# A change to a kernel

A Trainium2 kernel in raw Bass. Each change is traced through the code before it is run; then its result is given, and at the end why.

## The inputs

From the reference program:

~~~python
D_MODEL = 2048
BATCH = 1
SEQ = 256
DEPTH = 1
DEC_BATCH = 8
DEC_SEQ = 8
PAST_LEN = 2048
PAGE_SIZE = 128
N_META = 16
MIX_WIDTH = D_MODEL
GLA_WIDTH = MIX_WIDTH // 2
GLA_HEADS = 4
GLA_DV = GLA_WIDTH // GLA_HEADS
GLA_DK = GLA_DV // 2
GLA_KEY_WIDTH = GLA_HEADS * GLA_DK
GLA_RANK = 16
GLA_GATE_NORM = 16.0
GLA_CHUNK = 64
S5_WIDTH = MIX_WIDTH - GLA_WIDTH
S5_GROUP = 16
S5_GROUPS = S5_WIDTH // S5_GROUP
S5_STATE = 64
N_GROUPS = 4
EXPERTS_PER_GROUP = 8
N_EXPERTS = N_GROUPS * EXPERTS_PER_GROUP
EXPERT_HIDDEN = D_MODEL // 4
TOP_K = 2
EXPERT_BLOCK = 128
EPS = 1e-6
IN_COLS = 2 * GLA_KEY_WIDTH + 2 * GLA_WIDTH + GLA_RANK + S5_WIDTH
kernel_name = 'hymba_gla_s5_hmoe_step'
~~~

The reference program's inputs, by name, type and shape:

~~~text
x_prompt: float32 [1, 256, 2048]
x_sample: float32 [8, 8, 2048]
state_gla: float32 [1, 8, 4, 128, 256]
state_s5_re: float32 [1, 8, 64, 64]
state_s5_im: float32 [1, 8, 64, 64]
meta: float32 [16, 2048]
g_mix: float32 [1, 2048]
w_in: float32 [1, 2048, 4112]
w_gk2: float32 [1, 16, 512]
b_gk: float32 [1, 512]
g_gla: float32 [1, 4, 256]
lam_re: float32 [1, 64, 64]
lam_im: float32 [1, 64, 64]
log_dt: float32 [1, 64]
s5_b_re: float32 [1, 64, 64, 16]
s5_b_im: float32 [1, 64, 64, 16]
s5_c_re: float32 [1, 64, 16, 64]
s5_c_im: float32 [1, 64, 16, 64]
d_skip: float32 [1, 64, 16]
w_glu: float32 [1, 1024, 1024]
b_glu: float32 [1, 1024]
w_out: float32 [1, 2048, 2048]
g_ffn: float32 [1, 2048]
w_rg: float32 [1, 2048, 4]
b_rg: float32 [1, 4]
w_re: float32 [1, 4, 2048, 8]
b_re: float32 [1, 4, 8]
w_gate: float32 [1, 32, 2048, 512]
w_up: float32 [1, 32, 2048, 512]
w_down: float32 [1, 32, 512, 2048]
g_final: float32 [2048]
~~~

## The kernel

This version passes the check below. Parts that the changes do not touch are left out, as marked.

~~~python
import math
from contextlib import ExitStack
import concourse.bass as bass
from concourse import mybir
F32 = mybir.dt.float32
I32 = mybir.dt.int32
U32 = mybir.dt.uint32
BF16 = mybir.dt.bfloat16
ALU = mybir.AluOpType
ACT = mybir.ActivationFunctionType
AX = mybir.AxisListType
D = 2048
# ... lines 13 to 17 left out
TO = SEQ + NS
XT_ROWS = T // 3
XW = 256
H, DK, DV = 4, 128, 256
# ... lines 22 to 24 left out
LC = 4
NCK, NPC, NCO, MC = T // LC, NPRE // LC, TO // LC, N_META // LC
NB = NJ // 4
CL = 32
NCP = (NPRE + CL - 1) // CL
PADT = NCP * CL - NPRE
NCS = NS // CL
NCH = NCP + NCS
SPC = CL // DSEQ
NG, EPG, NE, HID = 4, 8, 32, 512
CAP = 32
EPR = 4
SLOTS = EPR * CAP
NA = 2 * TO
NOVF = (NA - 1) // (CAP + 1)
NROUND = NE // EPR
# ... lines 41 to 43 left out
EPS = 1e-6
# ... lines 45 to 50 left out
NO_ROW = 4096
ARENA = 53188
TILES = ([("u", c) for c in range(8)] + [("a", 0)] + [("q", h) for h in range(4)] + [("k", h) for h in range(4)]
         + [("v", m) for m in range(8)] + [("r", m) for m in range(2)] + [("gk", h) for h in range(4)]
         + [("r", m) for m in range(2, 8)] + [("glu", c) for c in range(8)])
TIDX = {t: i for i, t in enumerate(TILES)}
# ... lines 57 to 74 left out
    def sync(self):
        if self.n:
            self.eng.wait_ge(self.sem, self.n)
class Region:
    def __init__(self, arena, start, size):
        self.arena, self.at, self.end = arena, start, start + size
# ... lines 81 to 94 left out
def build(nc, A):
    ctx = ExitStack()
    with ctx:
        def sem(name):
            return ctx.enter_context(nc.semaphore(name))
        arena = ctx.enter_context(nc.sbuf_tensor("arena", [128, ARENA], F32))
        ps = ctx.enter_context(nc.psum_tensor("ps", [128, 8, 512], F32))
        SIZE_A, SIZE_B, SIZE_C, SIZE_D = 24576, 8192, 5120, 12288
# ... lines 103 to 122 left out
        rT = ra.take(8, TO)
# ... lines 124 to 141 left out
        o_all = Region(arena, at_u, 2688).take(NCH - 1, DV)
# ... lines 143 to 146 left out
        Psel = r.take(3, SLOTS)
# ... lines 148 to 151 left out
        fold, slotL = r.take(128), r.take(128)
# ... lines 153 to 156 left out
        xcol, wrow, wq, rowf, rowc = r.take(1), r.take(1), r.take(1), r.take(1), r.take(1)
# ... lines 158 to 162 left out
        GUs = r.take(HID)
        Hs = r.take(4, CAP)
        HT = r.take(4, CAP)
# ... lines 166 to 168 left out
        mixT = Region(arena, at_c, SIZE_C).take(16, TO)
# ... lines 170 to 173 left out
        row_scale, tok = r.take(128), r.take(3, 2)
# ... lines 175 to 196 left out
        S = r.take(H, DV)
# ... lines 198 to 218 left out
        ident = r.take(128)
# ... lines 220 to 254 left out
        ssum = r.take(16)
# ... lines 256 to 331 left out
        st_added = sem("st_added")
        o_sqrt = sem("o_sqrt")
        o_rstd = sem("o_rstd")
        o_scaled = sem("o_scaled")
        o_turned = sem("o_turned")
        mix_gla = sem("mix_gla")
# ... lines 338 to 360 left out
        weights_used = sem("weights_used")
# ... lines 362 to 368 left out
        gu_copied = sem("gu_copied")
        gu_turned = sem("gu_turned")
        silu_ready = sem("silu_ready")
        hid_ready = sem("hid_ready")
# ... lines 373 to 378 left out
        last_added = sem("last_added")
# ... lines 380 to 382 left out
        fin_ss = [sem(f"fin_ss{t}") for t in range(3)]
        fin_rstd = [sem(f"fin_rstd{t}") for t in range(3)]
# ... lines 385 to 388 left out
        wq_ready = sem("wq_ready")
        rowf_ready = sem("rowf_ready")
# ... lines 391 to 398 left out
        XB = (2, 3, 5, 6)
        OB = ((0, 1, 4), (5, 6, 4))
        FB = (5, 7)
        TR = [128, 128, 64]
# ... lines 403 to 408 left out
        def st_count(c):
            return 2 * min(c, NCP) + 2 * SPC * max(c - NCP, 0)
# ... lines 411 to 415 left out
        def gate_up(i):
            return ps[:, 1, 256 * (i % 2):256 * (i % 2) + 256].rearrange("p (k x t) -> p k x t", k=4, x=2)
# ... lines 418 to 421 left out
        def _(sp):
# ... lines 423 to 426 left out
            def load_chunk(n):
                kind, i = CHUNKS[n]
                if n >= 2:
# ... lines 430 to 432 left out
                    else:
                        sp.wait_ge(proj_done, TIDX[(k0, 2 * i0 + 1)] + 1)
                if kind == "glu":
                    src, dst = w_glu[:, :, 256 * i:256 * i + 256], ring[n % 2][:, 0:2048]
                elif kind == "out":
                    src, dst = w_out[:, :, 256 * i:256 * i + 256], ring[n % 2]
                else:
                    c0 = COL0[kind] + 256 * i
                    src, dst = w_in[:, :, c0:c0 + 256], ring[n % 2]
# ... lines 442 to 446 left out
                sp.dma_start(dst.rearrange("p (k n) -> p k n", n=256), src).then_inc(ring_loaded[n % 2], 16)
# ... lines 448 to 479 left out
            for n in range(2, CIDX[("out", 2)]):
# ... lines 481 to 486 left out
                if n == CIDX[("glu", 2)]:
                    sp.wait_ge(proj_done, TIDX[("glu", 0)])
# ... lines 489 to 491 left out
            def expert_weights(e, first, pieces, fine=False):
                step = 1 if fine else 2
                for j in pieces[::step]:
                    if j < 8:
                        name, at = ("w_gate", "w_up")[j // 2 % 2], 2 * (j // 4) + j % 2
                        src, used = A[name][0].rearrange("e (p k) n -> e p (k n)", k=KT), 4 * (j // 4) + 2 * (j % 2) + 2
                    else:
                        src, at, used = A["w_down"][0].rearrange("e (p k) n -> e p (k n)", k=4), j - 8, j + 1
                    if not fine:
                        used += 2 if j < 8 else 1
                    if first is not None:
                        sp.wait_ge(weights_used, 12 * first + (used - 12))
# ... lines 504 to 506 left out
            sp.wait_ge(st_added, 2 * st_count(NCH))
# ... lines 508 to 511 left out
            def store_rows(c):
                cols = slice(256 * c, 256 * c + 256)
                sp.wait_ge(h_added, 3 * c + 2)
                sp.dma_start(hn_rows[0:SEQ, cols].rearrange("(t p) d -> p t d", p=128), hrow[:, 0:2, cols]).then_inc(hn_stored, 16)
                sp.wait_ge(h_added, 3 * c + 3)
                sp.dma_start(hn_rows[SEQ:TO, cols], hrow[0:NS, 2, cols]).then_inc(hn_stored, 16)
            for i in range(2, 8):
                load_chunk(CIDX[("out", i)])
                if i == 2:
                    sp.wait_ge(mix_gla, 2 * (NCH - 1))
# ... lines 522 to 570 left out
            for t in range(3):
                sp.wait_ge(fin_ready, t + 1)
                sp.dma_start(outs[t], hn[0:TR[t], t, :]).then_inc(y_stored, 16)
            sp.wait_ge(y_scattered, 32)
        @block.gpsimd
        def _(pool):
# ... lines 577 to 585 left out
            keep(ident, [[1, 128]], 0, -1).then_inc(ident_made, 1)
# ... lines 587 to 698 left out
            def cols(tab, a, b):
# ... lines 700 to 752 left out
            for r_, name in enumerate(("re", "im")):
                pool.dma_start(A[f"new_s5_{name}_prompt"].rearrange("l b (j g) p -> (l b j) (g p)", g=2),
                               hlT[0:NJ, 3 * r_, :]).then_inc(stores, 16)
                dst = A[f"new_s5_{name}_sample"].rearrange("l b (j g) p -> (l b j) (g p)", g=2)
                for m in range(2):
                    pool.dma_start(dst[128 * m:128 * m + 128, :], hlT[:, 3 * r_ + 1 + m, :]).then_inc(stores, 16)
            pool.wait_ge(st_added, 2 * st_count(NCH))
# ... lines 760 to 812 left out
            for x in range(4):
                pool.dma_start(gfinX[CAP * x:CAP * x + CAP], A["g_final"][512 * x:512 * x + 512]
                               .rearrange("(a d) -> a d", a=1).broadcast_to([CAP, 512])).then_inc(gains_loaded, 16)
# ... lines 816 to 841 left out
        def _(act):
# ... lines 843 to 849 left out
            def load_table(func):
                st.sync()
                st(sc.activation(warm, ident[0:1, 0:1], func))
# ... lines 853 to 865 left out
            def root(t):
                act.wait_ge(xn_rstd, 2 * t + 1)
                sc.activation(xss[0:XT_ROWS, t:t + 1], xss[0:XT_ROWS, t:t + 1], ACT.Sqrt).then_inc(xn_sqrt, 1)
# ... lines 869 to 916 left out
            def read_y(c):
                act.wait_ge(h_used, c + 1)
                for q in range(4):
                    for i in range(LC):
                        at = zT[32 * q:32 * q + 32, c, i:TO:LC]
                        y = sc.activation(at, ps[32 * i:32 * i + 32, YB[c % 2], NCO * q:NCO * q + NCO], ACT.Copy)
                y.then_inc(y_read, 1)
            def evacuate(p):
# ... lines 925 to 937 left out
                elif kind in "qkv":
# ... lines 939 to 944 left out
                    if kind == "v":
                        h_, dst = i // 2, vT[:, i % 2].rearrange("p c (h i) -> p c h i", i=CL)
                    else:
                        h_, dst = i, kT
# ... lines 949 to 958 left out
                elif kind == "r":
                    sc.activation(rT[:, i, :], src[:, 0:TO], ACT.Silu).then_inc(proj_read, 1)
# ... lines 961 to 964 left out
            def gates():
                act.wait_ge(rotated, 2 * NB)
                act.wait_ge(proj_read, TIDX[("gk", 3)] + 1)
# ... lines 968 to 981 left out
            def copy_v(c):
                act.wait_ge(front_done, c + 1)
                if c >= 2:
                    act.wait_ge(st_done, st_count(c - 1))
                sc.activation(Vn[c % 2], ps[:, 4, 0:DV], ACT.Copy).then_inc(v_copied, 1)
            def read_o(c):
                if c >= 1:
                    act.wait_ge(o_done, c)
                    st(sc.activation(junk, ps[:, 6, 0:DV], ACT.Square, accum_out=gss[:, c - 1:c]))
                    sc.activation(o_all[:, c - 1, :], ps[:, 6, 0:DV], ACT.Copy).then_inc(o_read, 1)
            def scale_o(chunks):
                for c in chunks:
                    sc.activation(o_all[:, c, :], o_all[:, c, :], ACT.Copy, scale=gss[:, 16 + c:17 + c]).then_inc(o_scaled, 1)
            for p in range(len(TILES)):
# ... lines 996 to 1018 left out
                if TILES[p] == ("glu", 5):
                    act.wait_ge(o_sqrt, 1)
                    sc.activation(gss[:, 0:NCH - 1], gss[:, 0:NCH - 1], ACT.Sqrt).then_inc(o_sqrt, 1)
# ... lines 1022 to 1037 left out
            for i in range(8):
                for t in range(3):
# ... lines 1040 to 1042 left out
                    sc.activation(hjunk[0:TR[t]], hrow[0:TR[t], t, 256 * i:256 * i + 256], ACT.Square,
                                  accum_out=ssp[0:TR[t], t, i:i + 1]).then_inc(h_ss, 1)
# ... lines 1045 to 1050 left out
            sc.activation(hss[:, 0:3], hss[:, 0:3], ACT.Sqrt).then_inc(h_rstd, 1)
# ... lines 1052 to 1055 left out
            for i in range(2):
                act.wait_ge(ex_in, i + 1)
                x_ = (x4.rearrange("p t g -> p (t g)"), x1.rearrange("p t g -> p (t g)"))[i]
                sc.activation(x_, x_, ACT.Exp).then_inc(ex_out, 1)
            def expert(m, i, inputs, last=False, ending=False):
                n = EPR * m + i
                if isinstance(n, int) and n == 0:
                    act.wait_ge(small_done, 1)
                act.wait_ge(gu_turned, n + 1)
                sc.activation(Hs, gate_up(i)[:, :, 0, :], ACT.Silu).then_inc(silu_ready, 1)
                if last:
                    return
                first = isinstance(m, int) and m == 0
                if first and i == 0:
                    return
                act.wait_ge(weights_used, 12 * (n + 1))
                if ending:
                    sc.activation(Os3[0:64], ps[0:64, 6, :], ACT.Copy).then_inc(out_a, 2)
                    return
                if not first:
                    act.wait_ge(sc_done, 6 * m)
                for i_ in (0, 1) if first and i == 1 else (i,):
                    for x in range(2):
                        sc.activation(Os[CAP * i_:CAP * i_ + CAP, 512 * x:512 * x + 512],
                                      ps[CAP * x:CAP * x + CAP, 6 + i_ % 2, :], ACT.Copy).then_inc(out_a, 1)
# ... lines 1081 to 1090 left out
            expert(0, 2, None)
            expert(0, 3, 1)
            n_over = act.value_load(novf[0:1, 0:1], min_val=0, max_val=NOP)
            with act.Fori(1, NROUND - 1) as m:
                expert(m, 0, None)
                expert(m, 1, None)
                expert(m, 2, None)
                expert(m, 3, m + 1)
            with act.If(n_over > 0):
                with act.Fori(0, NOP) as o:
                    expert(o + (NROUND - 1), 0, o + (NROUND - 1))
                    for i in range(1, EPR):
                        expert(o + (NROUND - 1), i, None)
                act.nop()
            def token_root(t):
                act.wait_ge(last_added, 2 * (t + 1))
                sc.activation(hn[0:TR[t], t, :], hrow[0:TR[t], t, :], ACT.Square, accum_out=ssum[0:TR[t], 8 + t:9 + t])\
                  .then_inc(fin_rstd[t], 1)
                act.wait_ge(fin_ss[t], 1)
                sc.activation(ssum[0:TR[t], 8 + t:9 + t], ssum[0:TR[t], 8 + t:9 + t], ACT.Sqrt).then_inc(fin_rstd[t], 1)
            m_last = n_over + (NROUND - 1)
            expert(m_last, 0, m_last)
            copy_gains((0, 1, 2, 3))
            expert(m_last, 1, None)
            expert(m_last, 2, None, False, True)
            load_table(ACT.Sqrt)
# ... lines 1117 to 1126 stand in the diff
            act.wait_ge(yq_root, 1)
            sc.activation(ssq[:, 1:2], ssq[:, 1:2], ACT.Sqrt).then_inc(yq_root, 1)
        @block.vector
        def _(dve):
            ve = nc.vector
            st = Steps(dve, dve_steps)
            def mean(t):
                v = xss[0:XT_ROWS, t:t + 1]
                dve.wait_ge(xn_sq, t + 1)
                ve.tensor_scalar(v, v, 1.0 / D, EPS, ALU.mult, ALU.add).then_inc(xn_rstd, 1)
# ... lines 1137 to 1139 left out
            def part(n):
                t, g = n // 4, n % 4
                dve.wait_ge(xn_turned, n + 1)
                ve.tensor_tensor(xnT[:, 4 * g:4 * g + 4, XT_ROWS * t:XT_ROWS * t + XT_ROWS],
                                 ps[:, XB[n % 4], 0:4 * XT_ROWS].rearrange("p (k t) -> p k t", k=4),
# ... lines 1145 to 1235 left out
            def kernel_blocks(c):
# ... lines 1237 to 1250 left out
                for i in range(1, 3):
                    for i_ in range(i):
                        at = 32 * (3 - i + i_)
# ... lines 1254 to 1324 left out
            dve.wait_ge(proj_read, TIDX[("gk", 3)] + 1)
# ... lines 1326 to 1352 left out
            ve.tensor_tensor(bp, bc(lastp, 2, CL), bp, ALU.subtract).then_inc(gate_b, 1)
# ... lines 1354 to 1359 left out
            def front(c):
# ... lines 1361 to 1365 left out
                if c >= 1:
                    dve.wait_ge(st_done, st_count(c))
# ... lines 1368 to 1379 left out
            def add_states(c, which=None):
                sample = c >= NCP
                for s_ in which or range(SPC if sample else 1):
                    dve.wait_ge(st_done, st_count(c) + (4 * (s_ // 2) + 3 + s_ % 2 if sample else 2))
                    for h_ in range(H):
                        b_, at = state_bank(c, s_, h_)
                        if sample:
                            dst = sstate[c - NCP][:, s_, h_]
                            dcol = eb[:, c, h_, DSEQ * s_ + DSEQ - 1:DSEQ * s_ + DSEQ]
                        else:
                            dst, dcol = S[:, h_], eb[:, c, h_, CL - 1:CL]
                        if c == 0 and h_ == 0:
                            dve.wait_ge(masks_made, 3)
                        if h_ == 0 and c >= 1:
                            dve.wait_ge(st_added, 2 * st_count(c))
                        ve.scalar_tensor_tensor(out=dst, in0=dst, scalar=dcol, in1=ps[:, b_, at:at + DV], op0=ALU.mult,
                                                op1=ALU.add).then_inc(st_added, 1)
            def gate_s5(c):
                dve.wait_ge(proj_read, TIDX[("glu", c)] + 1)
                dve.wait_ge(z_ready, 1)
                ve.tensor_tensor(mixT[:, 8 + c, :], glu_t[c % 2], zT[:, c, :], ALU.mult).then_inc(mix_s5, 1)
            for c in range(NCH - 1):
# ... lines 1402 to 1404 left out
                if kind == "glu":
                    gate_s5(i)
                    m = slice(2 * i, 2 * i + 2)
                    st(ve.tensor_tensor(rT[:, m], rT[:, m], bc(ggla[:, m].unsqueeze(2), 2, TO), ALU.mult))
            front(NCH - 1)
            add_states(NCH - 1, range(2))
            dve.wait_ge(o_read, NCH - 1)
            g10 = gss[:, 0:NCH - 1]
            ve.tensor_scalar(g10, g10, 1.0 / DV, EPS, ALU.mult, ALU.add).then_inc(o_sqrt, 1)
            gate_s5(4)
# ... lines 1415 to 1430 stand in the diff
                    dve.wait_ge(wout_done, 3 * i + t + 1)
                    if t < 2:
                        d_ = hrow[:, t, 256 * i:256 * i + 256]
                        ve.tensor_tensor(d_, d_, ps[:, OB[i % 2][t], 0:256], ALU.add).then_inc(h_added, 1)
                    else:
# ... lines 1436 to 1442 left out
            for t in range(3):
                st(ve.tensor_reduce(hss[0:TR[t], t:t + 1], ssp[0:TR[t], t, :], AX.X, ALU.add))
            st.sync()
            ve.tensor_scalar(hss[:, 0:3], hss[:, 0:3], 1.0 / D, EPS, ALU.mult, ALU.add).then_inc(h_rstd, 1)
# ... lines 1447 to 1449 left out
            ve.reciprocal(tok[:, :, 1], hss[:, 0:3]).then_inc(h_rstd, 1)
# ... lines 1451 to 1523 left out
            ve.tensor_scalar(rowid, ps[:, 1, 0:1], -1.0, float(NO_ROW), ALU.mult, ALU.add).then_inc(row_known, 1)
# ... lines 1525 to 1562 left out
            def spread_copies():
                for i, dst in enumerate((slotB, ewtB)):
                    dve.wait_ge(spread_done, i + 1)
                    ve.tensor_copy(dst, ps[:, 4 + 2 * i:6 + 2 * i, 0:TO]).then_inc(spread_copied, 1)
            def way_back(m, column=slotp):
# ... lines 1568 to 1572 left out
                else:
                    dve.wait_ge(whalf, m)
                    ve.tensor_scalar(slotp, slotp, float(SLOTS), None, ALU.add).then_inc(wstep, 1)
# ... lines 1576 to 1582 left out
            def add_part(m, i, last=False):
                t, j = i // 2, i % 2
                b_ = 4 - 2 * j
                dve.wait_ge(sc_done, 6 * m + i + (7 if last else 1))
                d_ = hrow[0:TR[t], t, 1024 * j:1024 * j + 1024]
                ve.tensor_tensor(d_, d_, ps[0:TR[t], b_:b_ + 2, :].rearrange("p b c -> p (b c)"), ALU.add)\
                    .then_inc(last_added if last else sc_added, 1)
            def expert(m, i, inputs, ahead=None, sel=None, column=slotp, ending=False):
                n, first = EPR * m + i, isinstance(m, int) and m == 0
# ... lines 1592 to 1596 left out
                if back:
                    if ahead is not None:
                        name_row(ahead)
                    add_part(m - 1, 0)
                    add_part(m - 1, 1)
                if ending:
                    for x in range(4):
# ... lines 1604 to 1612 stand in the diff
                    add_part(m - 1, 2)
                    add_part(m - 1, 3)
                if i and inputs is not None:
                    x_parts(inputs)
                dve.wait_ge(silu_ready, n + 1)
                ve.tensor_tensor(HT, Hs, gate_up(i)[:, :, 1, :], ALU.mult)\
                    .then_inc(hid_ready, 1)
# ... lines 1620 to 1625 stand in the diff
                    way_back(m, column)
                elif sel is not None and not start:
                    select(sel)
                if start:
                    return
# ... lines 1631 to 1636 stand in the diff
                for i_ in (0, 1) if late else (i,):
                    for x in range(2, 4):
                        ve.tensor_copy(Os[CAP * i_:CAP * i_ + CAP, 512 * x:512 * x + 512],
                                       ps[CAP * x:CAP * x + CAP, 6 + i_ % 2, :]).then_inc(out_b, 1)
                if late:
# ... lines 1642 to 1644 left out
            def name_row(m):
                dve.wait_ge(rows_named, m + 1)
                ve.tensor_scalar(row_scale, ident, ps[:, 3, 1:2], None, ALU.mult)
                ve.tensor_scalar(rowid, ps[:, 3, 0:1], -1.0, float(NO_ROW), ALU.mult, ALU.add).then_inc(row_known, 1)
# ... lines 1649 to 1651 left out
            def x_parts(m, to=xT):
# ... lines 1653 to 1657 left out
                for i in range(4):
# ... lines 1659 to 1661 left out
                    ve.tensor_tensor(to[:, 4 * i:4 * i + 4], ps[:, 2 + i % 2, :].rearrange("p (k t) -> p k t", k=4),
                                     bc(gT[:, 4 * i:4 * i + 4].unsqueeze(2), 2, SLOTS), ALU.mult)\
                      .then_inc((xT_a, xT_b)[i % 2], 1)
            def select(m):
                dve.wait_ge(p_ready, 3 * m)
                ve.tensor_scalar(slot, slot, float(SLOTS), None, ALU.add).then_inc(p_step, 1)
                dve.wait_ge(p_step, m)
                for t in range(3):
                    ve.tensor_scalar(Psel[:, t], slot, destf[:, t, 0:1], None, ALU.is_equal).then_inc(p_half, 1)
                dve.wait_ge(p_half, 3 * m + 3)
                for t in range(3):
                    ve.scalar_tensor_tensor(out=Psel[:, t], in0=slot, scalar=destf[:, t, 1:2], in1=Psel[:, t],
                                            op0=ALU.is_equal, op1=ALU.add).then_inc(p_ready, 1)
            expert(0, 0, 0, None, 1)
            expert(0, 1, None, 1)
            expert(0, 2, None)
            expert(0, 3, 1, None, 2)
            dve.wait_ge(hn_ready, 3)
            n_over = dve.value_load(novf[0:1, 0:1], min_val=0, max_val=NOP)
            with dve.Fori(1, NROUND - 1) as m:
                expert(m, 0, None, m + 1)
                expert(m, 1, None)
                expert(m, 2, None)
                expert(m, 3, m + 1, None, m + 2)
            dve.wait_ge(whalf, NROUND - 1)
            st(ve.tensor_scalar(slotp, slotp, float(SLOTS), None, ALU.add))
            st.sync()
            with dve.If(n_over > 0):
                with dve.Fori(0, NOP) as o:
                    expert(o + (NROUND - 1), 0, o + NROUND, None, o + (NROUND + 1))
# ... lines 1692 to 1702 stand in the diff
                ve.scalar_tensor_tensor(out=hn[rr, t, :], in0=hrow[rr, t, :], scalar=ssum[rr, 12 + t:13 + t],
                                        in1=gfin[rr], op0=ALU.mult, op1=ALU.mult).then_inc(fin_ready, 1)
            m_last = n_over + (NROUND - 1)
            dve.wait_ge(rconst, 2)
            expert(m_last, 0, None, None, None, slotq)
            dve.wait_ge(wsel_ready, m_last + 1)
            ve.tensor_reduce(wrow, Wsel, AX.X, ALU.add).then_inc(wrow_ready, 1)
            ve.scalar_tensor_tensor(out=Wh, in0=slotB, scalar=slot3, in1=ewtB, op0=ALU.is_equal, op1=ALU.mult)\
                .then_inc(whalf, 1)
            dve.wait_ge(whalf, m_last + 2)
            ve.tensor_tensor(Wsel3, Wh[:, 0], Wh[:, 1], ALU.add).then_inc(wsel_ready, 1)
            expert(m_last, 1, None)
            dve.wait_ge(p_ready, 3 * (m_last + 2))
            for t in range(3):
                ve.tensor_scalar(Psel[:, t], slotL, destf[:, t, 0:1], None, ALU.is_equal).then_inc(p_half, 1)
            dve.wait_ge(p_half, 3 * (m_last + 3))
            for t in range(3):
                ve.scalar_tensor_tensor(out=Psel[:, t], in0=slotL, scalar=destf[:, t, 1:2], in1=Psel[:, t],
                                        op0=ALU.is_equal, op1=ALU.add).then_inc(p_ready, 1)
            expert(m_last, 2, None, None, None, slotp, True)
            n = EPR * m_last + (EPR - 1)
# ... lines 1724 to 1731 stand in the diff
            dve.wait_ge(rowf_ready, 1)
            ve.tensor_tensor(rowf, rowf, xcol, ALU.add).then_inc(rowf_ready, 1)
            dve.wait_ge(rowf_ready, 2)
            ve.tensor_copy(row_p, rowf).then_inc(rows_ready, 1)
            ve.tensor_scalar(rowc, rowf, 4.0 * SEQ, 4.0 * NO_ROW, ALU.is_lt, ALU.mult).then_inc(rowf_ready, 1)
            dve.wait_ge(rowf_ready, 3)
# ... lines 1738 to 1749 stand in the diff
            ve.scalar_tensor_tensor(out=yq, in0=ps[:, 7, :], scalar=wq, in1=hsel, op0=ALU.mult, op1=ALU.add)\
                .then_inc(yq_ready, 1)
            dve.wait_ge(yq_folded, 1)
            ve.tensor_scalar(ssq[:, 1:2], ps[:, 1, 2:3], 1.0 / D, EPS, ALU.mult, ALU.add).then_inc(yq_root, 1)
            dve.wait_ge(yq_root, 2)
# ... lines 1755 to 1761 left out
        def _(pe):
# ... lines 1763 to 1765 left out
            for r_ in range(2):
                te.transpose(ps[:, 4, NJ * r_:NJ * r_ + NJ], lam_ld[:, r_, :], ident[0:NJ, 0:NJ])
            pe.wait_ge(ldt_spread, 1)
            te.transpose(ps[:, 4, 2 * NJ:3 * NJ], ldt_x.rearrange("j g p -> j (g p)"), ident[0:NJ, 0:NJ]).then_inc(prm_turned, 1)
            def repeat_turns(count):
                for k in range(count):
                    te.transpose(ps[:, 7, 0:XT_ROWS], xr[:, 1, k % KT:D:KT], ident[0:XT_ROWS, 0:XT_ROWS])
# ... lines 1773 to 1822 left out
            def s5_in(c):
# ... lines 1824 to 1826 left out
                te.transpose(ps[:, YB[c % 2], TO:TO + 128], KT_, ident).then_inc(pad_turned, 1)
# ... lines 1828 to 1850 left out
            def gla_front(c):
# ... lines 1852 to 1860 left out
                if c > NCP:
                    pe.wait_ge(st_added, 2 * st_count(c))
# ... lines 1863 to 1867 left out
            def gla_back(c):
# ... lines 1869 to 1873 left out
                if c >= 1:
                    pe.wait_ge(st_added, 2 * st_count(c))
# ... lines 1876 to 1879 left out
                if c:
                    te.matmul(ps[:, 6, 0:DV], PTm[c % 2], Vn[c % 2], start=True, stop=False, skip_group_check=True)
                    for s_ in range(SPC if sample else 1):
                        for h_ in range(H):
                            rows = slice(CL * h_, CL * h_ + CL)
                            lhs = qexp[:, h_, s_, :] if sample else qT[:, c, h_, :]
                            rhs = sstate[c - NCP][:, s_, h_] if sample else S[:, h_]
                            last = s_ == (SPC if sample else 1) - 1
                            mm = te.matmul(ps[rows, 6, 0:DV], lhs, rhs, start=False, stop=last, skip_group_check=True)
# ... lines 1889 to 1891 left out
                else:
                    pe.wait_ge(st_done, st_count(c) + 1)
                    states(c, 0, (2, 3)).then_inc(st_done, 1)
            def states(c, s_, heads):
                for h_ in heads:
                    rows = slice(CL * h_, CL * h_ + CL)
                    b_, at = state_bank(c, s_, h_)
                    mm = te.matmul(ps[:, b_, at:at + DV], Kexp[rows, s_, :], Vn[c % 2][rows], start=True, stop=True)
                return mm
            def sample_states(c, s_):
                if s_:
                    pe.wait_ge(st_added, 2 * st_count(c) + 2 * H)
                n = st_count(c) + 2 * s_
                states(c, s_, (0, 1)).then_inc(st_done, 1)
                states(c, s_ + 1, (0, 1)).then_inc(st_done, 1)
                pe.wait_ge(st_done, n + 1)
# ... lines 1908 to 1914 stand in the diff
                    if GLA_BACK[c] == h_:
                        gla_back(c)
                    if GLA_FRONT[c] == h_:
                        gla_front(c)
            for p, (kind, i) in enumerate(TILES):
# ... lines 1920 to 1926 left out
                n = CIDX[(kind, i // 2)] if kind in ("u", "q", "k", "v", "r", "glu") else None
                if n is not None and n >= 1 and i % 2 == 0:
                    pe.wait_ge(ring_loaded[n % 2], 16 * (n // 2 + 1))
                if kind == "glu" and i == 0:
# ... lines 1931 to 1933 left out
                kt = 8 if kind == "glu" else 1 if kind == "gk" else KT
                if kind == "gk":
                    pe.wait_ge(proj_read, TIDX[("a", 0)] + 1)
                for k in range(kt):
# ... lines 1938 to 1954 left out
                    else:
                        w = ring[n % 2][:, 0:256 * kt].rearrange("p (k n) -> p k n", n=256)[:, k, 128 * (i % 2):128 * (i % 2) + 128]
                        x = zT[:, k, :] if kind == "glu" else xnT[:, k, N_META:T] if kind in "qr" else xnT[:, k, :]
                        o = out if kind not in ("q", "r", "glu") else out[:, 0:TO]
                        mm = te.matmul(o, w, x, start=(k == 0), stop=(k == kt - 1))
                    if p == 0 and k % 4 == 3 and k < 15:
                        mm.then_inc(raw_read, 1)
# ... lines 1962 to 1976 stand in the diff
                te.transpose(ps[0:NJ, 2 + r_, 0:128], hl[:, r_, 0, :], ident)
                for m in range(2):
                    mm = te.transpose(ps[:, 2 + r_, 128 + 128 * m:256 + 128 * m],
                                      hl[:, r_, 1 + 4 * m:5 + 4 * m, :].rearrange("p s j -> p (s j)"), ident)
                mm.then_inc(hl_turned, 1)
            def turn_h(i):
# ... lines 1983 to 1987 left out
                for k in range(2):
                    for t in range(2):
                        te.transpose(ps[:, 2 + k, 128 * t:128 * t + 128],
                                     hrow[:, t, 256 * i + 128 * k:256 * i + 128 * k + 128], ident)
                pe.wait_ge(h_added, 3 * i + 3)
                for k in range(2):
                    te.transpose(ps[:, 2 + k, SEQ:TO], hrow[0:NS, 2, 256 * i + 128 * k:256 * i + 128 * k + 128],
                                 ident[0:NS, 0:NS]).then_inc(hn_turned, 1)
            def logits(i):
                pe.wait_ge(wr_ready, 2)
                pe.wait_ge(hnT_ready, 2 * i + 2)
                for k in range(2):
                    mm = te.matmul(ps[64 * k:64 * k + NL, 7, 0:TO], Wr[:, 2 * i + k, :], hT[i % 2][:, k, :],
# ... lines 2001 to 2007 stand in the diff
                w = ring[n % 2].rearrange("p (k n) -> p k n", n=256)
                for t in range(3):
                    if t == 2 and i:
# ... lines 2011 to 2024 stand in the diff
                    if i and t == 1:
                        logits(i - 1)
            def stay_busy(count, cols=512):
                for k in range(count):
                    te.matmul(ps[:, 5, 0:cols], ident, hrow[:, k % 2, 0:cols], start=True, stop=True)
# ... lines 2030 to 2034 left out
            for t in range(3):
                mm = te.transpose(ps[0:TR[t], 4, NL * t:NL * t + NL], logT[:, 0, 128 * t:128 * t + TR[t]], ident[0:NL, 0:NL])
# ... lines 2037 to 2039 left out
            for t in range(4):
                for t2 in range(min(t + 1, 3)):
                    mm = te.matmul(ps[:, 4, NE * t:NE * t + NE], (tri16 if t2 == t else ones16)[0:TR[t2]], M01[0:TR[t2], t2, :],
# ... lines 2043 to 2101 left out
            def add_back(m, i):
                t, j = i // 2, i % 2
                if i == 0:
                    pe.wait_ge(out_a, 2 * EPR * (m + 1))
                    pe.wait_ge(out_b, 2 * EPR * (m + 1))
# ... lines 2107 to 2113 left out
            def add_back_pair(m, i):
                t, j = i // 2, i % 2
                if i == 0:
                    pe.wait_ge(gfin_ready, 4)
                    pe.wait_ge(sc_added, 6 * m)
                    pe.wait_ge(out_a, 2 * EPR * m + 4)
                    pe.wait_ge(out_b, 2 * EPR * m + 4)
                    pe.wait_ge(wsel_ready, m + 1)
                elif t == 1:
                    pe.wait_ge(sc_added, 6 * m + i - 1)
                for x in range(2):
                    mm = te.matmul(ps[0:TR[t], 4 - 2 * j + x, :], Wsel[0:2 * CAP, 128 * t:128 * t + TR[t]],
                                   Os[0:2 * CAP, 1024 * j + 512 * x:1024 * j + 512 * x + 512], start=True, stop=True)
                mm.then_inc(sc_done, 1)
            def add_back_third(m, i):
                t, j = i // 2, i % 2
                if i == 0:
                    pe.wait_ge(out_a, 2 * EPR * m + 6)
                    pe.wait_ge(out_b, 2 * EPR * m + 6)
# ... lines 2133 to 2135 left out
                else:
                    pe.wait_ge(last_added, i - 1)
                for x in range(2):
                    g = slice(CAP * (2 * j + x), CAP * (2 * j + x) + CAP)
                    mm = te.matmul(ps[0:TR[t], 4 - 2 * j + x, :], Wsel3[g, 128 * t:128 * t + TR[t]], Os3[g, :],
                                   start=True, stop=True)
                mm.then_inc(sc_done, 1)
            def take_rows(m):
                pe.wait_ge(p_ready, 3 * (m + 3))
                for t in range(3):
                    te.matmul(ps[:, 1, 0:1], Psel[0:TR[t], t, :], tok[0:TR[t], t, 0:1], start=(t == 0), stop=(t == 2))
                pe.wait_ge(wrow_ready, 1)
                pe.wait_ge(rconst, 2)
                te.matmul(ps[:, 1, 1:2], fold[SLOTS - CAP:SLOTS, :], wrow[SLOTS - CAP:SLOTS], start=True, stop=True)\
                  .then_inc(rows_named, 1)
                pe.wait_ge(last_added, 6)
                for t in range(3):
                    for x in range(4):
                        mm = te.matmul(ps[CAP * x:CAP * x + CAP, 6, :], Psel[0:TR[t], t, CAP * x:CAP * x + CAP],
                                       hrow[0:TR[t], t, 512 * x:512 * x + 512], start=(t == 0), stop=(t == 2))
                mm.then_inc(hsel_done, 1)
            def spread_gains(quarters):
                pe.wait_ge(gains_loaded, 7 * 16)
                for x in quarters:
                    if x >= 2:
                        pe.wait_ge(gfin_ready, x - 1)
                    te.matmul(ps[:, 2 + x % 2, :], ones[CAP * x:CAP * x + 1, :], gfinX[CAP * x:CAP * x + 1, :],
                              start=True, stop=True).then_inc(gains_spread, 1)
            def expert(m, i, inputs, ahead=None, turned=None, over=False, ending=False):
                n, first = EPR * m + i, isinstance(m, int) and m == 0
# ... lines 2166 to 2169 left out
                last = ending and i == EPR - 1
# ... lines 2171 to 2176 left out
                    pe.wait_ge(xT_a, 2 * rows + 2)
                    pe.wait_ge(xT_b, 2 * rows + 2)
                for q in range(4):
                    if start:
                        pe.wait_ge((xT_a, xT_b)[q % 2], q // 2 + 1)
# ... lines 2182 to 2189 stand in the diff
                    elif last or late or (first and i == 2 and q == 1):
                        loads = (3 if q == 1 else 2) if last else n
                        pe.wait_ge(piece_loaded[2 * q - 1], 16 * loads)
                        pe.wait_ge(piece_loaded[2 * q + 1], 16 * loads)
                    for k in range(2):
                        if ending and i == 2 and q == 3 and k == 1:
                            pe.wait_ge(sc_added, 6 * m + 4)
                        for x in range(4):
                            up, at = x // 2, 2 * k + x % 2
                            mm = te.matmul(ps[CAP * x:CAP * x + CAP, 0, :], xt[:, 4 * q + at, CAP * i:CAP * i + CAP],
                                           (next_first[up] if late and q == 0 else wpiece[4 * (q // 2) + 2 * up + q % 2])
                                           [:, HID * at:HID * at + HID],
                                           start=(q == 0 and k == 0), stop=(q == 3 and k == 1))
                        if k == 1:
                            mm.then_inc(weights_used, 2)
# ... lines 2205 to 2211 left out
                            pe.wait_ge(row_known, ahead + 1)
                        add_back(m - 1, 1)
                    if ending and i == 1 and q in (1, 2):
                        pe.wait_ge(sc_added, 6 * m)
                        spread_gains((2 * q - 2, 2 * q - 1))
# ... lines 2217 to 2225 stand in the diff
                elif i and inputs is not None:
                    turn_rows(inputs)
                pe.wait_ge(gu_copied, n + 1)
                if start:
                    pe.wait_ge(rconst, 2)
                for k in range(4):
                    at = 256 * (i % 2) + 2 * CAP * k
# ... lines 2233 to 2238 stand in the diff
                pe.wait_ge(hid_ready, n + 1)
                if first and i == 2:
                    pe.wait_ge(spread_copied, 2)
                if not first or i >= 2:
                    pe.wait_ge(out_a, 2 * (n - 1))
                    pe.wait_ge(out_b, 2 * (n - 1))
                for k in range(4):
                    if k % 2 == 0:
                        pe.wait_ge(piece_loaded[8 + k], 16 * (n + 1))
                    elif last or (late and k == 3):
                        pe.wait_ge(piece_loaded[8 + k], 32 if last and k == 3 else 16)
                    for x in range(4):
                        mm = te.matmul(ps[CAP * x:CAP * x + CAP, 6 + i % 2, :], HT[:, k, :],
# ... lines 2252 to 2257 stand in the diff
            expert(0, 0, 0)
            expert(0, 1, None, 1)
            expert(0, 2, None)
            expert(0, 3, 1)
            pe.wait_ge(small_done, 1)
            n_over = pe.value_load(novf[0:1, 0:1], min_val=0, max_val=NOP)
            with pe.Fori(1, NROUND - 1) as m:
                expert(m, 0, None, m + 1)
                expert(m, 1, None)
                expert(m, 2, None)
                expert(m, 3, m + 1)
            with pe.If(n_over > 0):
                with pe.Fori(0, NOP) as o:
                    for i in range(EPR):
                        expert(o + (NROUND - 1), i, None, None, o + NROUND, True)
                pe.nop()
            for i in range(EPR):
                expert(n_over + (NROUND - 1), i, None, None, NROUND - 1, False, True)
            pe.wait_ge(yq_ss, 1)
            te.matmul(ps[:, 1, 2:3], fold, ssq[:, 0:1], start=True, stop=True).then_inc(yq_folded, 1)
# ... lines 2278 to 2299 left out
~~~

## The check

Each version is built for the chip and then run in the instruction-level simulator with its race detector on. The run must end, and the outputs must be finite and agree with the reference within bounds. A version can fail by a data race, a semaphore race, a deadlock, NaN or inf, wrong values, a read of memory that it has not written, or a refusal by the build. The simulator fills memory that was never written with NaN and refuses most reads of bytes that still belong to an earlier tile.

## Change 1, to the kernel above

~~~diff
--- before.py
+++ after.py
@@ -1117,10 +1117,10 @@
             for t in range(3):
                 token_root(t)
             load_table(ACT.Silu)
+            expert(m_last, 3, None, True)
+            load_table(ACT.Sqrt)
             act.wait_ge(hsel_done, 1)
             sc.activation(hsel, ps[:, 6, :], ACT.Copy).then_inc(hsel_copied, 1)
-            expert(m_last, 3, None, True)
-            load_table(ACT.Sqrt)
             act.wait_ge(yq_ready, 1)
             act.wait_ge(sc_done, 6 * m_last + 12)
             sc.activation(Os[:, 0:512], yq, ACT.Square, accum_out=ssq[:, 0:1]).then_inc(yq_ss, 1)
@@ -1415,16 +1415,19 @@
             dve.wait_ge(o_sqrt, 2)
             ve.reciprocal(gss[:, 16:16 + NCH - 1], g10).then_inc(o_rstd, 1)
             add_states(NCH - 1, range(2, SPC))
-            for i in range(5, 8):
-                gate_s5(i)
-            st.sync()
-            for c in range(NCH - 1):
-                for hf in range(2):
-                    n = 2 * c + hf
-                    dve.wait_ge(o_turned, n + 1)
-                    dst = mixT[:, hf:8:2, CL * c:CL * c + CL]
-                    ve.tensor_tensor(dst, ps[:, XB[n % 4], 0:128].rearrange("p (h i) -> p h i", i=CL),
-                                     rT[:, hf:8:2, CL * c:CL * c + CL], ALU.mult).then_inc(mix_gla, 1)
+            def mix_o(chunks):
+                for c in chunks:
+                    at, cols = 256 * (c % 2), slice(CL * c, CL * c + CL)
+                    dve.wait_ge(o_turned, 10 if c == 4 else 4 * (c // 2) + 4)
+                    ve.tensor_tensor(mixT[:, 0:8, cols].rearrange("p (h f) i -> p f h i", f=2),
+                                     ps[:, 2 + c // 2, at:at + 256].rearrange("p (f h i) -> p f h i", f=2, i=CL),
+                                     rT[:, 0:8, cols].rearrange("p (h f) i -> p f h i", f=2), ALU.mult).then_inc(mix_gla, 2)
+            gate_s5(5)
+            gate_s5(6)
+            st.sync()
+            mix_o(range(5))
+            gate_s5(7)
+            mix_o(range(5, NCH - 1))
             dve.wait_ge(res_loaded, 48)
             for i in range(8):
                 for t in range(3):
@@ -1604,9 +1607,6 @@
                         add_part(m, x)
                 dve.wait_ge(weights_used, 12 * n + 8)
                 ve.tensor_copy(GUs, ps[:, 0, :]).then_inc(gu_copied, 1)
-                if ending:
-                    add_part(m, 4)
-                    add_part(m, 5)
                 if start:
                     select(sel)
                 if back:
@@ -1620,6 +1620,8 @@
                 if back:
                     add_part(m - 1, 4)
                     add_part(m - 1, 5)
+                if ending:
+                    add_part(m, 4)
                 if late:
                     to_diagonals()
                 elif back:
@@ -1631,6 +1633,7 @@
                 dve.wait_ge(weights_used, 12 * (n + 1))
                 if ending:
                     ve.tensor_copy(Os3[64:128], ps[64:128, 6, :]).then_inc(out_b, 2)
+                    add_part(m, 5)
                     return
                 if not first:
                     dve.wait_ge(sc_done, 6 * m)
@@ -1692,11 +1695,13 @@
                     for i in range(1, EPR):
                         expert(o + (NROUND - 1), i, None)
                 dve.nop()
+            def last_mean(t):
+                x_ = ssum[0:TR[t], 8 + t:9 + t]
+                dve.wait_ge(fin_rstd[t], 1)
+                ve.tensor_scalar(x_, x_, 1.0 / D, EPS, ALU.mult, ALU.add).then_inc(fin_ss[t], 1)
             def last_norm(t):
                 rr = slice(0, TR[t])
                 x_ = ssum[rr, 8 + t:9 + t]
-                dve.wait_ge(fin_rstd[t], 1)
-                ve.tensor_scalar(x_, x_, 1.0 / D, EPS, ALU.mult, ALU.add).then_inc(fin_ss[t], 1)
                 dve.wait_ge(fin_rstd[t], 2)
                 ve.reciprocal(ssum[rr, 12 + t:13 + t], x_).then_inc(fin_ss[t], 1)
                 dve.wait_ge(fin_ss[t], 2)
@@ -1724,8 +1729,17 @@
             for x in range(6):
                 add_part(m_last, x, True)
             dve.wait_ge(gfin_ready, 4)
+            last_mean(0)
             last_norm(0)
+            last_mean(1)
+            last_mean(2)
+            dve.wait_ge(weights_used, 12 * n + 8)
+            ve.tensor_copy(GUs, ps[:, 0, :]).then_inc(gu_copied, 1)
             last_norm(1)
+            dve.wait_ge(silu_ready, n + 1)
+            ve.tensor_tensor(HT, Hs, gate_up(EPR - 1)[:, :, 1, :], ALU.mult)\
+                .then_inc(hid_ready, 1)
+            last_norm(2)
             dve.wait_ge(rows_named, NROUND + 1)
             ve.tensor_copy(wq, ps[:, 1, 1:2]).then_inc(wq_ready, 1)
             ve.tensor_scalar(rowf, ps[:, 1, 0:1], -4.0, 4.0 * NO_ROW, ALU.mult, ALU.add).then_inc(rowf_ready, 1)
@@ -1738,12 +1752,6 @@
             ve.tensor_tensor(rowc, rowc, rowf, ALU.add).then_inc(rowf_ready, 1)
             dve.wait_ge(rowf_ready, 4)
             ve.tensor_scalar(row_s, rowc, -4.0 * SEQ, None, ALU.add).then_inc(rows_ready, 1)
-            last_norm(2)
-            dve.wait_ge(weights_used, 12 * n + 8)
-            ve.tensor_copy(GUs, ps[:, 0, :]).then_inc(gu_copied, 1)
-            dve.wait_ge(silu_ready, n + 1)
-            ve.tensor_tensor(HT, Hs, gate_up(EPR - 1)[:, :, 1, :], ALU.mult)\
-                .then_inc(hid_ready, 1)
             dve.wait_ge(hsel_copied, 1)
             dve.wait_ge(wq_ready, 1)
             dve.wait_ge(weights_used, 12 * (n + 1))
@@ -1908,7 +1916,17 @@
                 states(c, s_, (2, 3)).then_inc(st_done, 1)
                 pe.wait_ge(st_done, n + 2)
                 states(c, s_ + 1, (2, 3)).then_inc(st_done, 1)
+            def turn_o(chunks):
+                for c in chunks:
+                    for hf in range(2):
+                        at = 256 * (c % 2) + 128 * hf
+                        te.transpose(ps[:, 2 + c // 2, at:at + 128], o_all[:, c, 128 * hf:128 * hf + 128], ident)\
+                          .then_inc(o_turned, 1)
             def gla_half(h_):
+                if h_ == 2 * TIDX[("glu", 7)] + 1:
+                    pe.wait_ge(st_added, 2 * st_count(NCH))
+                    pe.wait_ge(o_scaled, 5)
+                    turn_o(range(5))
                 for c in range(NCH):
                     if c >= NCP and GLA_BACK[c] + 1 == h_:
                         sample_states(c, 2)
@@ -1962,15 +1980,9 @@
                     if p == 0 and k == 3:
                         spread_rstd()
                 mm.then_inc(proj_done, 1)
-            pe.wait_ge(st_added, 2 * st_count(NCH))
-            for c in range(NCH - 1):
-                pe.wait_ge(o_scaled, c + 1)
-                for hf in range(2):
-                    n = 2 * c + hf
-                    if n >= 4:
-                        pe.wait_ge(mix_gla, n - 3)
-                    te.transpose(ps[:, XB[n % 4], 0:128], o_all[:, c, 128 * hf:128 * hf + 128], ident).then_inc(o_turned, 1)
-            pe.wait_ge(mix_gla, 2 * (NCH - 1) - 2)
+            pe.wait_ge(mix_gla, 10)
+            pe.wait_ge(o_scaled, NCH - 1)
+            turn_o(range(5, NCH - 1))
             pe.wait_ge(hl_saved, 2 * NB)
             pe.wait_ge(st_added, 2 * st_count(NCH))
             for r_ in range(2):
@@ -2001,7 +2013,6 @@
                                    start=(i == 0), stop=(i == 7), skip_group_check=True)
                 return mm
             pe.wait_ge(mix_s5, 8)
-            pe.wait_ge(mix_gla, 2 * (NCH - 1))
             for i in range(8):
                 n = CIDX[("out", i)]
                 pe.wait_ge(ring_loaded[n % 2], 16 * (n // 2 + 1))
@@ -2011,14 +2022,17 @@
                         pe.wait_ge(h_added, 3 * i)
                     elif i >= 2:
                         pe.wait_ge(h_added, 3 * (i - 2) + t + 1)
-                    for m in range(16):
+                    for k in range(16):
+                        m = (8 + k) % 16
+                        if i == 0 and t == 0 and m == 0:
+                            pe.wait_ge(mix_gla, 2 * (NCH - 1))
                         if t < 2:
                             mm = te.matmul(ps[:, OB[i % 2][t], 0:256], mixT[:, m, 128 * t:128 * t + 128], w[:, m, :],
-                                           start=(m == 0), stop=(m == 15))
+                                           start=(k == 0), stop=(k == 15))
                         else:
                             for x in range(2):
                                 mm = te.matmul(ps[NS * x:NS * x + NS, OB[i % 2][t], 0:128], mixT[:, m, SEQ:TO],
-                                               w[:, m, 128 * x:128 * x + 128], start=(m == 0), stop=(m == 15))
+                                               w[:, m, 128 * x:128 * x + 128], start=(k == 0), stop=(k == 15))
                     mm.then_inc(wout_done, 1)
                     if i and t == 0:
                         turn_h(i - 1)
@@ -2182,8 +2196,6 @@
                     if last and q < 3:
                         add_back_third(m, 2 * q)
                         add_back_third(m, 2 * q + 1)
-                    if last and q == 2:
-                        take_rows(m)
                     if q % 2 == 0:
                         pe.wait_ge(piece_loaded[2 * q], 16 * (n + 1))
                         pe.wait_ge(piece_loaded[2 * q + 2], 16 * (n + 1))
@@ -2217,9 +2229,6 @@
                     if ending and i == 2 and q == 1:
                         for x in range(4):
                             add_back_pair(m, x)
-                    if ending and i == 2 and q == 3:
-                        add_back_pair(m, 4)
-                        add_back_pair(m, 5)
                 if back:
                     add_back(m - 1, 2)
                     add_back(m - 1, 3)
@@ -2233,6 +2242,10 @@
                     mm = te.matmul(ps[:, 1, at:at + 2 * CAP], GUs[:, k:HID:4], fold2.rearrange("p x t -> p (x t)"),
                                    start=True, stop=True)
                 mm.then_inc(gu_turned, 1)
+                if last:
+                    take_rows(m)
+                if ending and i == 2:
+                    add_back_pair(m, 4)
                 if back:
                     add_back(m - 1, 4)
                     add_back(m - 1, 5)
@@ -2252,6 +2265,8 @@
                                        (next_down[k] if late else wpiece[8 + k])[:, 512 * x:512 * x + 512],
                                        start=(k == 0), stop=(k == 3))
                     mm.then_inc(weights_used, 1)
+                if ending and i == 2:
+                    add_back_pair(m, 5)
                 if late:
                     spread()
                     name_rows(ahead)
~~~

### Trace

1. Hunks in order.
- Act tail: `expert(m_last, 3, None, True)` and the Sqrt table load move ahead of the `hsel_done` copy of bank 6.
- DVE `mix_o`: reads banks 2 to 6, waits `o_turned`, increments `mix_gla` by 2; `gate_s5(7)` lands between the two halves.
- DVE ending parts: `add_part(m, 4)` follows HT, `add_part(m, 5)` follows the Os3 copy.
- `last_mean` is split from `last_norm`; the last GUs copy and HT multiply move ahead of the `rows_named` wait.
- PE `turn_o`: banks `2 + c // 2`, chunks 0-4 inside glu 7 and 5-9 after it; two `mix_gla` waits go.
- Output projection: m runs 8..15, then 0..7, with the `mix_gla` wait at m == 0.
- PE `take_rows(m)`: from q == 2 of the last expert to just after `gu_turned`, using banks 1 and 6.
- `add_back_pair` 4 and 5 move later.

2. Chunk counts: NPRE is 272, so NCP = 9; NCS = 2, NCH = 11, ten output chunks. Banks are 2,2,3,3,4,4,5,5,6,6, and the last column is 256+128+128 = 512, one whole bank. `o_turned` goes to 20. DVE waits 4,4,8,8,10 and then 12,16,16,20,20. Chunk 0 waits for both chunks of bank 2. Chunk 4 waits for 10, and PE writes chunk 5 into the same bank 4 only after `pe.wait_ge(mix_gla, 10)`, that is, five chunks at 2 each. The shared bank is covered.

3. Layout of `mix_o`: o_all has partition 32h+i, so its transpose has columns h,i at offset 128f. `"p (f h i) -> p f h i"` agrees with mixT index 2h+f. Three free dimensions fit the 3-D patterns of the Vector engine's tensor_tensor layout, and only one input is PSUM.

4. Can the wait inside glu 7 hang? It asks for `st_added` 2*st_count(11) = 68 and `o_scaled` 5. The final `add_states` precedes `gate_s5(5)` on DVE and needs gate 4, not glu 7. Act takes the square root at glu 5, after chunk 10's output was read, so the back half of chunk 10 precedes this point. The `scale_o` calls and the `gla_half` calls are left out; no printed line makes them wait for glu 7. Then `gate_s5(7)` follows `mix_o(range(5))`, whose transposes PE issues before finishing glu 7. No cycle shows.

5. Removed waits on `mix_gla`: the hl transposes write banks 2 and 3, whose chunks 0-3 were read by count 10. The first output matmuls write bank 0, behind `mix_s5` 8, which covers the last projection's evacuation. mixT rows 0-7 are first read at k = 8 of i=0, t=0, after `mix_gla` 20, and later reads follow in PE order. Bank 4 (t=2) and banks 5, 6 (i=1) come after 20. The start and stop flags follow k. This reordering holds.

6. Pair parts: part 4 writes banks 4 and 5, part 5 banks 2 and 3. The retained `pe.wait_ge(sc_added, 6 * m + 4)` in q == 3 precedes both, so the earlier reads are over. DVE adds part 4 after HT; PE issues pair 4 before waiting on `hid_ready`. DVE adds part 5 after the Os3 copy; PE issues pair 5 after the down products. Each has its producer free to run. Whether `add_back_third` waits for `sc_added` 6m+6 sits in lines 2133-2135, left out.

7. The last norms: `last_mean(0)` answers Act's square 0; `last_norm(0)` needs its root; means 1 and 2 follow. Act then finishes all three roots and enters expert 3. DVE copies GUs after `weights_used` 12n+8, which PE reaches without `gu_copied`. PE turns, Act does Silu, DVE makes HT. `last_norm(1)` needs only the root Act has already been enabled to take. No deadlock; `rows_named` is consumed afterwards and PE gives it before waiting on `hid_ready`.

8. `take_rows` in its new place. The last expert has i = 3, so `gate_up(3)` is bank 1, columns 256:512, on 128 partitions. Its last matmul does `mm.then_inc(gu_turned, 1)`. Act waits `act.wait_ge(gu_turned, n + 1)` and reads `gate_up(i)[:, :, 0, :]`, bank 1. The next PE instructions are now `te.matmul(ps[:, 1, 0:1], Psel[...]...)` and the fold product into `ps[:, 1, 1:2]`: bank 1, all four quadrants.

9. Does a wait keep them apart? `p_ready` 3(m+3) was given by DVE before expert 2's ending; `wrow_ready` during expert 0/1; `rconst` 2 is older still. All three are met long before. `pe.wait_ge(last_added, 6)` comes after the bank 1 writes, and is also met already, since the GUs copy follows the six adds in DVE order. `pe.wait_ge(hid_ready, n + 1)`, the line that would prove Act and DVE have read bank 1, comes after `take_rows`. So PE's writes and Act's Silu read both start from `gu_turned`, unordered.

10. Do disjoint columns excuse it? Bytes differ: 0:2 against 256:512, and `start=True` clears only bits. The Trainium skill's PSUM page says otherwise for the bank: a TensorE write and a ScalarE read in one bank and quadrant at once raise a collision even at disjoint columns, and readers get wrong data. In the version before, `take_rows` ran at q == 2, after expert 2's `hid_ready`, and DVE copied wq and rowf out of bank 1 before issuing the GUs copy that releases the turns, so all bank 1 uses were serialized. The move removes that.

11. Is the overlap real in time? Four short matmuls follow the turning matmul directly on PE, while Act is parked on `gu_turned` after the Silu load. Both start within a semaphore's latency. DVE's HT read could meet them too if PE is late. Bank 6 is clear: Os3 copies precede, by `out_a`/`out_b` at m's +6, and hsel is read after `hsel_done`; expert 3's down product uses bank 7.

12. Weighing: the glu-side change is guarded bank by bank. The ending leaves one unordered pair, PE's `take_rows` writes in bank 1 against Act's Silu read (and then DVE's multiply) of bank 1, on every schedule without an ordering edge. The forecast is a data race of the PSUM bank kind; the remaining doubt is whether the detector counts disjoint columns and the few left-out lines.

Verdict before the run: it fails with a data race (chance of passing: 27 in 100).

### Result

The version failed with a data race.

~~~text
PsumBankConflict: PSUM bank conflict (core 0): Activation READ(ps) and the earlier PE WRITE(ps) both use PSUM bank 1, partitions 0-31, and nothing orders them: the earlier instruction is PE instruction #3729 and engine Activation is only synchronized with PE instructions through #3727.
Prior Instruction I-7327 :  PE Matmult out=[dt.float32@ps_set+512:[[4096, 128], [1, 1]]] in=[dt.float32@arena_set+37186:[[53188, 128], [1, 1]], dt.float32@arena_set+24704:[[53188, 128], [1, 128]]] start_tensor_calc=False stop_tensor_calc=False tile_size=(128, 128) tile_position=(0, 0) 
Current Instruction I-1986 : ACT Activation wait:S[gu_turned]>=R[Activation_tmp_1983] out=[dt.float32@arena_set+29184:[[53188, 128], [1, 128]]] in=[dt.float32@ps_set+768:[[4096, 128], [64, 4], [1, 32]], 0, 1, 0] func=ActivationFunctionType.Silu  update:S[silu_ready]++1
~~~

## Trying a fix

Steps 8 and 9 found this fault. PE #3729 is the fold product of `take_rows` into bank 1; Activation I-1986 is the Silu at ps+768, synchronized only through #3727. The repair must place `take_rows` after `pe.wait_ge(hid_ready, n + 1)`, which covers both the Silu and the multiply.

~~~diff
--- before.py
+++ after.py
@@ -2243,6 +2243,4 @@
                                    start=True, stop=True)
                 mm.then_inc(gu_turned, 1)
-                if last:
-                    take_rows(m)
                 if ending and i == 2:
                     add_back_pair(m, 4)
@@ -2251,4 +2249,6 @@
                     add_back(m - 1, 5)
                 pe.wait_ge(hid_ready, n + 1)
+                if last:
+                    take_rows(m)
                 if first and i == 2:
                     pe.wait_ge(spread_copied, 2)
~~~

The vector multiply waits for `silu_ready` and gives `hid_ready`, so both bank 1 reads precede the moved writes. The vector engine gives `hid_ready` before it waits for `rows_named`, and Act waits for `hsel_done` only after its Silu, so no cycle forms. Counts stay the same. The down product uses bank 7, apart from bank 6. The main remaining doubt is the later `add_part(m, 5)` against `add_back_third`, whose wait likely stands in left-out lines. Chance of passing: 87 in 100.

The patched version passed the check.

The patch cures the fault: `take_rows` now starts only after both reads of bank 1. The passing run confirms this in the simulator; the patched version was not run on a chip. The overlap with Silu and the multiply is given up, even for the bank 6 products. Those did not need the wait: where the text before the patch says that `take_rows` must come after it, that holds at most for the four bank 1 products. The same text calls PE #3729 "the fold product", which is false: ps+512 with start and stop False is the t == 1 term of the `Psel` product. The `add_part(m, 5)` doubt rests on left-out lines.

## Why change 1 failed

The deciding rule is from the Trainium skill's PSUM page: a TensorE write and a ScalarE read in one bank and quadrant at the same time collide even at disjoint columns, with error 1004 and mostly wrong data for the reader. On a chip this fault would show when the two overlap in time; the version was not run on one.

Before the change, `take_rows` ran at q == 2, after expert 2's `hid_ready`, and DVE read both results before the GUs copy that releases the turns.

The trace in hindsight. The forecast was right, and by the right cause. Steps 8 and 9 decided it and hold. Recounted: 11 chunks, `st_added` 68, `o_turned` waits 4, 4, 8, 8, 10, 12, 16, 16, 20, 20, and four bank 1 matmuls in `take_rows`.

The result settles step 12's doubt: the checker does count disjoint columns of a bank. Step 4's absence of a cycle and step 6's `sc_added` question rested on left-out lines; the patched version, which keeps those parts, ran to the end. Step 11's later DVE read was not the reported pair, and the wait for `hid_ready` covers it as well.

To carry over. When a PE block moves past the matmul that releases another engine's PSUM read, compare the block's banks and 32-partition quadrants, not its columns, with those being read. Where a write shares both with the read, find an ordering that proves the read is over before that write; writes to other banks or quadrants do not need it for this rule.
